# A change to a kernel

A Trainium2 kernel in Tile for eight cores. Each change is traced through the code before it is run; then its result is given, and at the end why.

## The reference

~~~python
import jax, jax.numpy as jnp
from jax import lax
import numpy as np
D_MODEL = 1024
BATCH = 1
SEQ = 2048
DEPTH = 1
CHUNK = 64
D_MIX = D_MODEL
HEAD_DIM = 64
N_HEADS_A = 8
N_HEADS_B = 8
D_A = N_HEADS_A * HEAD_DIM
D_B = N_HEADS_B * HEAD_DIM
SG_BLOCK = 128
Q_BLOCK = 128
D_FF = 2816
CONV_W = 3
EPS = 1e-6
D_IN = 2 * D_A + 3 * D_B + N_HEADS_B
kernel_name = "hymba_gmlp_fox_convffn"
def rms_norm(x, g):
    xf = x.astype(jnp.float32)
    y = xf * lax.rsqrt(jnp.mean(xf * xf, axis=-1, keepdims=True) + EPS)
    return (y * g.astype(jnp.float32)).astype(x.dtype)
def spatial_gating(u, v, ln_g, w_s, b_s):
    B, S, _ = u.shape
    n = S // SG_BLOCK
    v = v.reshape(B, n, SG_BLOCK, N_HEADS_A, HEAD_DIM)
    vf = v.astype(jnp.float32)
    mu = jnp.mean(vf, axis=-1, keepdims=True)
    var = jnp.mean(jnp.square(vf - mu), axis=-1, keepdims=True)
    vn = ((vf - mu) * lax.rsqrt(var + EPS) * ln_g.astype(jnp.float32)).astype(u.dtype)
    pos_chunk = jnp.arange(SG_BLOCK) // CHUNK
    mask = pos_chunk[:, None] >= pos_chunk[None, :]
    w = jnp.where(mask[None], w_s, 0).astype(u.dtype)
    mixed = jnp.einsum('hts,bnshd->bnthd', w, vn) + b_s.T.astype(u.dtype)[None, None, :, :, None]
    out = u.reshape(B, n, SG_BLOCK, N_HEADS_A, HEAD_DIM) * mixed
    return out.reshape(B, S, D_A)
def forgetting_attention(q, k, v, f_logit):
    B, S, H, Dh = q.shape
    n = S // Q_BLOCK
    scale = Dh ** -0.5
    c = jnp.cumsum(jax.nn.log_sigmoid(f_logit.astype(jnp.float32)), axis=1)
    c = c.transpose(0, 2, 1)
    qb = q.reshape(B, n, Q_BLOCK, H, Dh).transpose(1, 0, 3, 2, 4)
    cb = c.reshape(B, H, n, Q_BLOCK).transpose(2, 0, 1, 3)
    kpos = jnp.arange(S)
    def block(args):
        i, qi, ci = args
        s = jnp.einsum('bhtd,bshd->bhts', qi, k, preferred_element_type=jnp.float32) * scale
        s = s + ci[..., :, None] - c[:, :, None, :]
        qpos = i * Q_BLOCK + jnp.arange(Q_BLOCK)
        s = jnp.where(kpos[None, :] <= qpos[:, None], s, -jnp.inf)
        p = jax.nn.softmax(s, axis=-1)
        return jnp.einsum('bhts,bshd->bthd', p.astype(v.dtype), v)
    out = lax.map(block, (jnp.arange(n), qb, cb))
    return out.transpose(1, 0, 2, 3, 4).reshape(B, S, H * Dh)
def conv_ffn(h, w_up, w_conv, b_conv, w_down):
    a = h @ w_up
    C = a.shape[-1]
    a = lax.conv_general_dilated(
        a, w_conv[:, None, :].astype(a.dtype), window_strides=(1,),
        padding=[(CONV_W - 1, 0)], dimension_numbers=('NWC', 'WIO', 'NWC'),
        feature_group_count=C) + b_conv.astype(a.dtype)
    g, val = jnp.split(a, 2, axis=-1)
    return (jax.nn.silu(g) * val) @ w_down
def setup_float32(seed: int = 0) -> dict:
    key = jax.random.key(0)
    ks = jax.random.split(key, 14)
    L = DEPTH
    nrm = jax.random.normal
    return {
        "x": nrm(ks[0], (BATCH, SEQ, D_MODEL), jnp.float32),
        "norm_mix_g": 1.0 + 0.02 * nrm(ks[1], (L, D_MODEL), jnp.float32),
        "w_in": nrm(ks[2], (L, D_MODEL, D_IN), jnp.float32) * D_MODEL ** -0.5,
        "f_bias": 3.0 + 0.5 * nrm(ks[3], (L, N_HEADS_B), jnp.float32),
        "sg_ln_g": 1.0 + 0.02 * nrm(ks[4], (L, N_HEADS_A, HEAD_DIM), jnp.float32),
        "sg_w": nrm(ks[5], (L, N_HEADS_A, SG_BLOCK, SG_BLOCK), jnp.float32) * SG_BLOCK ** -0.5,
        "sg_b": 1.0 + 0.1 * nrm(ks[6], (L, N_HEADS_A, SG_BLOCK), jnp.float32),
        "w_out": nrm(ks[7], (L, D_MIX, D_MODEL), jnp.float32) * D_MIX ** -0.5,
        "norm_ffn_g": 1.0 + 0.02 * nrm(ks[8], (L, D_MODEL), jnp.float32),
        "w_up": nrm(ks[9], (L, D_MODEL, 2 * D_FF), jnp.float32) * D_MODEL ** -0.5,
        "w_conv": nrm(ks[10], (L, CONV_W, 2 * D_FF), jnp.float32) * CONV_W ** -0.5,
        "b_conv": 0.02 * nrm(ks[11], (L, 2 * D_FF), jnp.float32),
        "w_down": nrm(ks[12], (L, D_FF, D_MODEL), jnp.float32) * D_FF ** -0.5,
        "norm_final_g": 1.0 + 0.02 * nrm(ks[13], (D_MODEL,), jnp.float32),
    }
def reference_float32(x, norm_mix_g, w_in, f_bias, sg_ln_g, sg_w, sg_b, w_out,
              norm_ffn_g, w_up, w_conv, b_conv, w_down, norm_final_g):
    B, S, _ = x.shape
    for l in range(DEPTH):
        h = rms_norm(x, norm_mix_g[l])
        z = h @ w_in[l]
        o = 0
        u_a = jax.nn.gelu(z[..., o:o + D_A], approximate=False); o += D_A
        v_a = jax.nn.gelu(z[..., o:o + D_A], approximate=False); o += D_A
        q_b = z[..., o:o + D_B].reshape(B, S, N_HEADS_B, HEAD_DIM); o += D_B
        k_b = z[..., o:o + D_B].reshape(B, S, N_HEADS_B, HEAD_DIM); o += D_B
        v_b = z[..., o:o + D_B].reshape(B, S, N_HEADS_B, HEAD_DIM); o += D_B
        f_logit = z[..., o:o + N_HEADS_B] + f_bias[l].astype(z.dtype)
        out_a = spatial_gating(u_a, v_a, sg_ln_g[l], sg_w[l], sg_b[l])
        out_b = forgetting_attention(q_b, k_b, v_b, f_logit)
        x = x + jnp.concatenate([out_a, out_b], axis=-1) @ w_out[l]
        x = x + conv_ffn(rms_norm(x, norm_ffn_g[l]), w_up[l], w_conv[l], b_conv[l], w_down[l])
    return rms_norm(x, norm_final_g)
_drawn_inputs = setup_float32
def setup_float32(seed=0):
    import zlib
    import numpy as np
    out = dict(_drawn_inputs(seed))
    spreads = {}
    factors = {'norm_mix_g': 3.347,
     'sg_ln_g': 7.966,
     'norm_ffn_g': 12.255,
     'b_conv': 24.799,
     'norm_final_g': 20.645,
     'sg_b': 2.865}
    for name, (base, spread) in spreads.items():
        noise = np.random.default_rng([zlib.crc32(name.encode()), seed]).standard_normal(out[name].shape)
        drawn = base * np.exp(spread * noise) if base else spread * noise
        out[name] = __import__('jax').numpy.asarray(drawn.astype(out[name].dtype))
    for name, factor in factors.items():
        out[name] = (out[name] * factor).astype(out[name].dtype)
    return out
def setup_inputs():
    return {k: jnp.asarray(v).astype(jnp.bfloat16) for k, v in setup_float32(0).items()}
def reference(**inputs):
    out = reference_float32(**{k: v.astype(jnp.float32) for k, v in inputs.items()})
    return jax.tree.map(lambda v: v.astype(jnp.bfloat16), out)
~~~

## The kernel

This version passes the check below. Parts that the changes do not touch are left out, as marked.

~~~python
import numpy as np
import concourse.bass as bass
from concourse import mybir
from concourse.kernels.custom_comms.operand import get_peer_info
from concourse.libnrt import PhysicalAddress, logical_to_physical_core_id
BF = mybir.dt.bfloat16
F32 = mybir.dt.float32
AF = mybir.ActivationFunctionType
ALU = mybir.AluOpType
AX = mybir.AxisListType
NEG = -1.0e30
EPS = 1e-6
# ... lines 13 to 20 left out
def _kernel(tc, ins, outs):
    nc = tc.nc
    out = outs[0]
    V, S, P, T = nc.vector, nc.scalar, nc.gpsimd, nc.tensor
    SYNC = mybir.DependencyInfo(mybir.DependencyClass.Sync, mybir.DependencyReason.DATA)
    def gate(dma, on):
        tc.add_manual_dep(dma.ins, on.ins.name, SYNC, reason="pace the weight loads")
# ... lines 28 to 30 left out
    big = big_cm.__enter__()
    WO, LATE, X2 = 45056, 45056 + 16384, 45056 + 16384 + 24576
    xs = cpool.tile([128, 2, 1024], BF, name="xs")
    ident = cpool.tile([128, 128], BF, name="ident")
# ... lines 35 to 41 left out
    prm_a = cpool.tile([128, 24], F32, name="prm_a")
    prm_b = cpool.tile([128, 88], F32, name="prm_b")
    prm_c = cpool.tile([128, 88], F32, name="prm_c")
# ... lines 45 to 47 left out
    hm = [[cpool.tile([128, 4, 130], BF, name=f"hm{m}{h}") for h in range(2)] for m in range(2)]
    halo_s = cpool.tile([128, 16], BF, name="halo_s")
    halo_r = cpool.tile([128, 9, 16], BF, name="halo_r")
    w_vf = big.tile([128, 8, 520], BF, name="w_vf", offset=0)
    w_qk = [big.tile([128, 8, 512], BF, name=f"w_qk{w}", offset=8320 + 8192 * w) for w in range(2)]
    w_ua = [big.tile([128, 8, 512], BF, name=f"w_ua{w}", offset=8320 + 16384 + 8192 * w) for w in range(2)]
    PT = [big.tile([128, n * 512], BF, name=f"PT{n}", offset=o) for n, o in ((8, 0), (7, 8192), (6, 15360), (5, 21504))]
    w_dn = [big.tile([128, 2, 1024], BF, name=f"w_dn{c}", offset=4096 * c) for c in range(11)]
# ... lines 56 to 58 left out
    nc.scalar.dma_start(out=prm_in_a[0:8, :], in_=r8(ins["norm_mix_g"][0]))
    nc.scalar.dma_start(out=fb[:], in_=ins["f_bias"][0].partition_broadcast(128))
    for m in range(2):
        nc.sync.dma_start(out=xs[:, m, :], in_=ins["x"][0, m * 128:(m + 1) * 128, :])
    w_in = ins["w_in"][0].rearrange("(k p) c -> p k c", p=128)
    nc.sync.dma_start(out=w_vf[:], in_=w_in[:, :, 2048:2568])
    for w in range(2):
        nc.sync.dma_start(out=w_qk[w][:], in_=w_in[:, :, 1024 + 512 * w:1536 + 512 * w])
    for w in (1, 0):
# ... lines 68 to 81 stand in the diff
        def ps_t(name, dt=F32):
            return bank(7, name, dt)
        prm_in_b = sp.tile([88, 128], BF, name="prm_in_b")
        prm_in_c = sp.tile([88, 128], BF, name="prm_in_c")
# ... lines 86 to 89 left out
        lng = big.tile([128, 512], BF, name="lng", offset=LATE + 20544)
        sgw = big.tile([128, 8, 128], BF, name="sgw", offset=LATE + 21568)
        S.preload_act_table_set("natural_log_exp_and_others")
# ... lines 93 to 101 left out
        P.dma_start(out=sel[:], in_=nc.inline_tensor(sel_np, name="sel_tab")[:, :])
        P.affine_select(out=ident[:], in_=ones[:], pattern=[[-1, 128]], compare_op=ALU.is_equal, fill=0.0, base=0,
                        channel_multiplier=1)
        P.affine_select(out=negtri[:], in_=negone[:], pattern=[[1, 128]], compare_op=ALU.is_ge, fill=0.0, base=0,
                        channel_multiplier=-1)
        wps0 = ps_t("warm_ps")
        def warm_up(n):
            for _ in range(n):
                T.matmul(wps0[:, 0:512], lhsT=warm[:, 0:128], rhs=warm[:], start=True, stop=True)
        warm_up(9)
        nc.sync.dma_start(out=lng[:], in_=ins["sg_ln_g"][0].rearrange("h d -> (h d)").partition_broadcast(128))
        nc.sync.dma_start(out=prm_in_b[0:44, :], in_=r8(ins["w_conv"][0, 0]))
        nc.sync.dma_start(out=prm_in_b[44:88, :], in_=r8(ins["w_conv"][0, 1]))
        nc.sync.dma_start(out=prm_in_c[0:44, :], in_=r8(ins["w_conv"][0, 2]))
        nc.sync.dma_start(out=prm_in_c[44:88, :], in_=r8(ins["b_conv"][0]))
        qT = big.tile([128, 2048], BF, name="qT", offset=LATE)
        kT = big.tile([128, 2048], BF, name="kT", offset=LATE + 4096)
        vr = big.tile([128, 16, 65], BF, name="vr", offset=LATE + 8192)
        q_snd = big.tile([64, 8, 256], BF, name="q_snd", offset=LATE + 10272)
        k_snd = big.tile([64, 8, 256], BF, name="k_snd", offset=LATE + 14368)
        c_snd = sp.tile([24, 256], BF, name="c_snd")
        v_snd = big.tile([128, 8, 2, 65], BF, name="v_snd", offset=LATE + 18464)
        pair = lambda x: float(np.array([x * 0x10001], np.uint32).view(np.float32)[0])
        one2, mone2 = pair(0x3F80), pair(0xBF80)
# ... lines 126 to 132 stand in the diff
        V.memset(mhalf[:], -0.5)
        V.memset(halo_r[:, 0, :], 0.0)
        P.affine_select(out=mask_ts[:], in_=zeros[:], pattern=[[-1, 128]], compare_op=ALU.is_ge, fill=NEG, base=0,
                        channel_multiplier=1)
        P.affine_select(out=mask_st[:], in_=zeros[:], pattern=[[1, 128]], compare_op=ALU.is_ge, fill=NEG, base=0,
                        channel_multiplier=-1)
        P.dma_start(out=sgw[:], in_=ins["sg_w"][0].rearrange("h t s -> t h s"))
        P.dma_start(out=prm_in_a[8:16, :], in_=r8(ins["norm_ffn_g"][0]))
        P.dma_start(out=prm_in_a[16:24, :], in_=ins["sg_b"][0])
# ... lines 142 to 146 left out
        tpa = ps_1("tpa", BF)
        T.transpose(tpa[:, 0:8], prm_in_a[0:8, :], ident[0:8, 0:8])
        S.activation(out=junk[:], in_=xs[:, 0, :], func=AF.Square, accum_out=ss[:, 0:1])
        V.tensor_tensor_reduce(out=xn[:, 1, :], in0=xs[:, 1, :], in1=xs[:, 1, :], scale=1.0, scalar=0.0, op0=ALU.mult,
                               op1=ALU.add, accum_out=ss[:, 1:2])
        S.activation(out=rs[:], in_=ss[:], func=AF.Ln, bias=eps[:], scale=1.0 / 1024)
        S.activation(out=rs[:], in_=rs[:], func=AF.Exp, scale=-0.5)
        warm_up(2)
        tps = []
        for m in range(2):
            V.tensor_scalar(out=xn[:, m, :], in0=xs[:, m, :], scalar1=rs[:, m:m + 1], scalar2=None, op0=ALU.mult)
# ... lines 158 to 162 left out
        V.tensor_copy(out=prm_a[:, 0:8], in_=tpa[:, 0:8])
# ... lines 164 to 184 left out
        V.tensor_tensor(out=fa[:], in0=fps[:, 0:16].rearrange("p (m h) -> p m h", m=2),
                        in1=fb[:].unsqueeze(1).to_broadcast([128, 2, 8]), op=ALU.add)
        S.activation(out=fe[:], in_=fa[:], func=AF.Abs)
        S.activation(out=fe[:], in_=fe[:], func=AF.Exp, scale=-1.0)
        S.activation(out=fe[:], in_=fe[:], func=AF.Ln, bias=1.0)
        V.scalar_tensor_tensor(out=ls[:], in0=fa[:], scalar=0.0, in1=fe[:], op0=ALU.min, op1=ALU.subtract)
# ... lines 191 to 213 left out
        for w, snd in ((0, q_snd), (1, k_snd)):
            scl = 0.125 if w == 0 else 1.0
            for cp in range(2):
                ps = ps_1("qkps")
                for c in range(2):
                    for k in range(8):
                        T.matmul(ps[:, c * 256:(c + 1) * 256],
                                 lhsT=w_qk[w][:, k, (2 * cp + c) * 128:(2 * cp + c + 1) * 128],
                                 rhs=hT[:, k, :], start=(k == 0), stop=(k == 7))
                for e in range(2):
                    src = ps[64 * e:64 * e + 64, :].rearrange("p (c t) -> p c t", c=2)
                    dst = snd[:, 4 * e + 2 * cp:4 * e + 2 * cp + 2, :]
                    if cp == 0:
                        S.activation(out=dst, in_=src, func=AF.Copy, scale=scl)
                    else:
                        V.tensor_scalar(out=dst, in0=src, scalar1=scl, scalar2=None, op0=ALU.mult)
                if w == 0 and cp == 0:
                    decay()
        with tc.collective(replica_groups=GROUPS, shared_outs=[qT[0:64, :], kT[0:64, :], kT[67:70, :], vr[:]], sems=3) as cc:
            s_c, s_qk, s_v = cc.sems
            n_c = cc.remote_dma_broadcast_einops(
                kT[67:70, :].rearrange("p (r t) -> p r t", r=8), c_snd[:], remote_sem=s_c, rearrange="R (S a) t -> S a R t")
            nv = cc.remote_dma_broadcast_einops(
                vr[:].rearrange("p (r m) d -> p r (m d)", r=8), v_snd[:].rearrange("p s m d -> p s (m d)"),
                remote_sem=s_v, rearrange="R p S f -> S p R f")
            n = cc.remote_dma_broadcast_einops(
                qT[0:64, :].rearrange("p (r t) -> p r t", r=8), q_snd[:], remote_sem=s_qk, rearrange="R p S f -> S p R f")
            n += cc.remote_dma_broadcast_einops(
                kT[0:64, :].rearrange("p (r t) -> p r t", r=8), k_snd[:], remote_sem=s_qk, rearrange="R p S f -> S p R f")
# ... lines 243 to 250 stand in the diff
        vn = sp.tile([128, 2, 512], BF, name="vn")
        ua_ps = {}
        def ua(half, dst, m, k0=0, k1=8):
            if k0 == 0:
                ua_ps[half, m] = ps_2("uaps")
            ps = ua_ps[half, m]
            for k in range(k0, k1):
                T.matmul(ps[:, 0:512], lhsT=hT[:, k, m * 128:(m + 1) * 128], rhs=w_ua[half][:, k, :],
                         start=(k == 0), stop=(k == 7))
            if k1 == 8:
                S.activation(out=dst[:, m, :], in_=ps[:, 0:512], func=AF.Gelu)
        hv = lambda t: t[:].rearrange("p m (h d) -> p (m h) d", d=64)
        mu = sp.tile([128, 16], F32, name="mu")
        var = sp.tile([128, 16], F32, name="var")
        wT = sp.tile([128, 8, 128], BF, name="wT")
        pre = sp.tile([128, 8], F32, name="pre")
# ... lines 267 to 272 left out
        P.memset(pre[:], 0.0)
        P.memset(selr[64:70, :], 1.0)
        P.memset(selr[64:67, :], 0.0)
        def offsets():
            V.tensor_copy(out=tot[64:70, :], in_=kT[64:70, :].rearrange("p (r t) -> p r t", r=8)[:, :, 255])
            V.tensor_tensor_scan(out=pre[64:70, 1:8], data0=ones[64:70, 0:7], data1=tot[64:70, 0:7], initial=0.0,
                                 op0=ALU.mult, op1=ALU.add)
            ops = ps_1("ops")
            T.matmul(ops[:, 0:8], lhsT=selr[64:70, :], rhs=pre[64:70, :], start=True, stop=True)
            r3 = slice(64, 67)
            V.tensor_copy(out=oh[r3, :], in_=ops[r3, 0:8])
            V.scalar_tensor_tensor(out=o1[r3, :], in0=oh[r3, :], scalar=sel[r3, 0:1], in1=ops[r3, 0:8], op0=ALU.mult, op1=ALU.add)
            V.tensor_copy(out=om[r3, :], in_=o1[r3, :])
            for e in range(2):
                V.scalar_tensor_tensor(out=ol2[r3, :, e], in0=om[r3, :], scalar=sel[r3, 1:2], in1=o1[r3, :],
# ... lines 288 to 302 stand in the diff
        def sg_gain(x):
# ... lines 304 to 329 stand in the diff
        def p1_chunk(g, i, b0, b1):
            if g not in pm_of:
                pm_of[g] = sp.tile([128, 2, 4], F32, name="pm", tag="pm", bufs=3)
            ps = ps_1("p1")
            n = (b1 - b0) * 128
            diag = b1 == i + 1
            T.matmul(ps[:, 0:n], lhsT=qT[:, i * 128:(i + 1) * 128], rhs=kT[:, b0 * 128:b1 * 128], start=True, stop=not diag)
            if diag:
                T.matmul(ps[:, n - 128:n], lhsT=ident[:], rhs=mask_ts[:], start=False, stop=True)
# ... lines 339 to 355 stand in the diff
            ps = p2_of[g, c]
            pt = PT[(7 - g) % 4]
            q0 = g * 256
            n = 512 * h
            for b in range(4 * c + 2 * h, 4 * c + 2 * h + 2):
                diag = b >= 2 * g
                w = 128 if b == 2 * g + 1 else 256
                T.matmul(ps[:, n:n + w], lhsT=kT[:, b * 128:(b + 1) * 128], rhs=qT[:, q0 + 256 - w:q0 + 256],
                         start=True, stop=not diag)
                if diag:
                    T.matmul(ps[:, n:n + 128], lhsT=ident[:], rhs=mask_st[:], start=False, stop=True)
                n += w
            if h == 1 or 4 * c + 2 == 2 * g + 2:
# ... lines 369 to 379 stand in the diff
                o0 = b * 256 + (il * 128 if b < 2 * g + 1 else 0)
                T.matmul(ov[:, il * 65:il * 65 + 65], lhsT=pt[:, o0:o0 + 128], rhs=vr[:, b, :], start=(b == 0), stop=(b == i))
        def pv_rec(g):
            rec_of[g] = sp.tile([128, 2], F32, name="rec", tag="rec", bufs=2)
            V.reciprocal(out=rec_of[g][:], in_=ov_of[g][:, 0:130].rearrange("p (i d) -> p i d", i=2)[:, :, 64])
        def pv_norm(g):
            if g > 3:
                for il in range(2):
                    S.activation(out=o_snd[:, 2 * g + il, :], in_=ov_of[g][:, il * 65:il * 65 + 64], func=AF.Copy,
                                 scale=rec_of[g][:, il:il + 1])
            else:
                V.tensor_tensor(out=o_snd[:, 2 * g:2 * g + 2, :],
                                in0=ov_of[g][:, 0:130].rearrange("p (i d) -> p i d", i=2)[:, :, 0:64],
                                in1=rec_of[g][:].unsqueeze(2).to_broadcast([128, 2, 64]), op=ALU.mult)
        def attention(extra):
            p1 = [(g, i, b0, min(b0 + 4, i + 1)) for g in range(7, -1, -1) for i in (2 * g, 2 * g + 1) for b0 in range(0, i + 1, 4)]
            p2 = [(g, c, h) for g in range(7, -1, -1) for c in range((2 * g + 5) // 4) for h in range(2) if 4 * c + 2 * h < 2 * g + 2]
            pv = [(g, il, b0, min(b0 + 4, 2 * g + il + 1)) for g in range(7, -1, -1) for il in range(2)
                  for b0 in range(0, 2 * g + il + 1, 4)]
            pe = dve = act = pool = 0.0
            a_free, b_free = [0.0, 0.0, 0.0], [0.0, 0.0]
            ready_q, ready_p, normed, ov_at, later = {}, {}, {8: 0.0}, {}, []
            left = lambda lst, g: sum(1 for x in lst if x[0] == g)
# ... lines 403 to 409 stand in the diff
                    cand.append((min(a_free) + hop, 1))
                if p2:
                    g, c, h = p2[0]
                    if h:
                        t = 0.0
                    elif g in ready_q and (g > 3 or not left(pv, g + 4)):
                        t = max(ready_q[g], min(b_free) + hop)
                    else:
                        t = INF
# ... lines 419 to 434 stand in the diff
                    k = min(now)
# ... lines 436 to 450 stand in the diff
                    g, i, b0, b1 = p1.pop(0)
                    n = (b1 - b0) * 128
                    pe += n * 0.52 + (66 if b1 == i + 1 else 0)
                    x = a_free.index(min(a_free))
                    dve = max(dve, pe + hop) + 67 + 1.042 * n
                    a_free[x] = dve
                    p1_chunk(g, i, b0, b1)
# ... lines 458 to 464 stand in the diff
                            mixed.append(x)
# ... lines 466 to 481 stand in the diff
                        dve += tv
                elif k == 3:
                    g, c, h = p2.pop(0)
                    if h == 0:
                        bx = b_free.index(min(b_free))
                        b_free[bx] = INF
                    n = p2_half(g, c, h)
                    pe += (2 * 133) if 4 * c + 2 * h < 2 * g else 4 * 66 + 66
                    if n:
                        act = max(act, pe + hop) + 52 + n / 1.2
                        b_free[bx] = act
                    if not left(p2, g):
# ... lines 494 to 502 stand in the diff
                        def rec(t, g=g):
                            nonlocal dve
                            pv_rec(g)
                            dve = max(dve, t) + 77
                            later.append((dve + hop, lambda t, g=g: norm(t, g)))
                        def norm(t, g):
                            nonlocal act, dve
                            pv_norm(g)
                            if g > 3:
                                act = max(act, t) + 400
# ... lines 513 to 527 stand in the diff
        wps = {}
        def proj(m, nn, k0, k1):
            c = slice(nn * 512, nn * 512 + 512)
# ... lines 531 to 541 stand in the diff
                T.matmul(mx[:, h * 128:(h + 1) * 128], lhsT=wT[:, 4 * hh + h, :],
                         rhs=vn[:, :, 64 * (4 * hh + h):64 * (4 * hh + h) + 64], start=True, stop=True)
            for h4 in range(4):
                h = 4 * hh + h4
                V.scalar_tensor_tensor(
                    out=outa[:, :, 64 * h:64 * h + 64], in0=mx[:, h4 * 128:(h4 + 1) * 128].rearrange("p (m d) -> p m d", m=2),
                    scalar=prm_a[:, 16 + h:17 + h], in1=u[:, :, 64 * h:64 * h + 64], op0=ALU.add, op1=ALU.mult)
        def sg_out():
            tp = ps_1("tpo", BF)
            for m in range(2):
                for k in range(4):
                    T.transpose(tp[:, m * 512 + k * 128:m * 512 + (k + 1) * 128], outa[:, m, k * 128:(k + 1) * 128], ident[:])
            for m in range(2):
                V.tensor_copy(out=mix_s[:, m].rearrange("p k t -> p (k t)"), in_=tp[:, m * 512:m * 512 + 512])
        def ex(f, pe_cost, dve_cost):
            f()
            return pe_cost, dve_cost
        def u_part(x):
            ua(0, u, x // 4, 2 * (x % 4), 2 * (x % 4) + 2)
# ... lines 561 to 575 stand in the diff
        up_g = ins["w_up"][0].rearrange("(k p) (a c) -> p k a c", p=128, a=2)
        dn = ins["w_down"][0].rearrange("(j p) c -> p j c", p=128)
        wo = ins["w_out"][0].rearrange("(k p) c -> p k c", p=128)
        early = [(w_out[:, 2 * h:2 * h + 2, :], wo[:, 2 * h:2 * h + 2, :]) for h in range(2)]
        wb = ins["w_out"][0, 512:1024, :].rearrange("(j s e d) c -> e s d j c", s=2, e=2, d=64)
# ... lines 581 to 585 left out
        def load_early():
            total = sum(cst for cst, _ in reduces)
            acc, marks = 0, []
            for cst, r in reduces:
                marks.append((acc / total, r))
                acc += cst
# ... lines 592 to 598 stand in the diff
        with tc.collective(replica_groups=GROUPS, shared_outs=[o_rcv[:]], sems=1) as cc:
            (s_o,) = cc.sems
            n = cc.remote_dma_broadcast_einops(
                o_rcv[:], o_snd[:].rearrange("p (s m) d -> p s m d", s=8), remote_sem=s_o, rearrange="R p S m d -> S p m R d")
# ... lines 603 to 609 stand in the diff
            if nn == 0:
                P.tensor_scalar(out=ss2[m][0][:], in0=ss2[m][0][:], scalar1=EPS, scalar2=None, op0=ALU.add)
            else:
# ... lines 613 to 619 stand in the diff
                tph[m, h] = bank(((5, 6), (2, 7))[m][h], "tph", BF)
# ... lines 621 to 632 stand in the diff
                T.transpose(tpo[m][:, k * 128:(k + 1) * 128], o_rcv[:, m, 2 * k:2 * k + 2, :].rearrange("p r d -> p (r d)"), ident[:])
        arrive = V.tensor_copy(out=mix_o[1][:].rearrange("p k t -> p (k t)"), in_=tpo[1][:, 0:512])
        S.copy(out=mix_o[0][:].rearrange("p k t -> p (k t)"), in_=tpo[0][:, 0:512])
        for m in (1, 0):
            for nn in range(2):
                proj(m, nn, 4, 8)
# ... lines 639 to 641 left out
        normed(1)
# ... lines 643 to 645 left out
        normed(0)
        for h in range(2):
            P.tensor_copy(out=halo_s[:, 8 * h:8 * h + 8].rearrange("p (k t) -> p k t", k=4), in_=hm[1][h][:, :, 128:130])
        with tc.collective(replica_groups=GROUPS, shared_outs=[halo_r[:]], sems=1) as cc:
            (s_h,) = cc.sems
            n = cc.remote_dma_broadcast_einops(halo_r[:, 1:9, :], halo_s[:], remote_sem=s_h, repeat="R p f -> S p R f")
            cc.wait_inc(s_h, n, acquire=[halo_r[:]])
        dns = [(w_dn[c][:], dn[:, 2 * c:2 * c + 2, :]) for c in range(11)]
        nc.sync.dma_start(out=gfin[:], in_=ins["norm_final_g"][:].partition_broadcast(128))
# ... lines 655 to 658 left out
        for li, (dst, src) in enumerate(late):
            d = nc.sync.dma_start(out=dst, in_=src)
# ... lines 661 to 664 left out
    def to_first(cc, pieces):
        for arm in tc.SwitchCoreId([mybir.EngineType.Pool]):
# ... lines 667 to 669 left out
            if rank:
                info = get_peer_info(arm.pa, core(0))
                for sem, dst, src in pieces:
                    cc.remote_dma(dst[:, rank - 1, :], src, remote_sem=sem, pid=info.peer_pid,
                                  routing_id=info.peer_routing_id, dma_engine_mask=info.peer_dma_mask)
            else:
                total = sum(bin(get_peer_info(core(r), core(0)).peer_dma_mask).count("1") for r in range(1, 8))
                cc.wait_entry_barrier(synchronizes=[dst for _, dst, _ in pieces])
                for sem, dst, _ in pieces:
                    cc.wait_inc(sem, total, acquire=[dst])
    with tc.sbuf_pool(name="ffn", bufs=1, reuse_waits="tile") as fp:
        accs = {}
        ups_n = [0]
        acts = {}
        def up_mm(ps, m, j, a, c0, c1):
# ... lines 685 to 692 stand in the diff
                ups_n[0] += 1
                pss.append(ps)
                for lo in ([0] if between is None else [2]):
                    up_mm(ps, m, j, a, lo, 130)
            if between is not None:
                between()
                for a in range(2):
                    up_mm(pss[a], m, j, a, 0, 2)
            for a in range(2):
                ps = pss[a]
                c = a * NJ + j
                y = fp.tile([128, 128], F32, name=f"y{a}", tag=f"y{a}", bufs=3)
                S.activation(out=y[:], in_=ps[:, 2:130], func=AF.Identity, bias=prm_c[:, 44 + c:45 + c], scale=prm_c[:, c:c + 1])
                V.scalar_tensor_tensor(out=y[:], in0=ps[:, 1:129], scalar=prm_b[:, 44 + c:45 + c], in1=y[:],
                                       op0=ALU.mult, op1=ALU.add)
                z = fp.tile([128, 128], BF if a else F32, name=f"z{a}", tag=f"z{a}", bufs=3)
                V.scalar_tensor_tensor(out=z[:], in0=ps[:, 0:128], scalar=prm_b[:, c:c + 1], in1=y[:], op0=ALU.mult, op1=ALU.add)
                zs.append(z)
            return zs
        def gate_up(m, j, zs):
            sg = fp.tile([128, 128], BF, name="sg", tag="sg", bufs=3)
            S.activation(out=sg[:], in_=zs[0][:], func=AF.Silu)
            at = fp.tile([128, 128], BF, name="at", tag="at", bufs=9)
            P.tensor_tensor(out=at[:], in0=sg[:], in1=zs[1][:], op=ALU.mult)
            acts[m, j] = at
# ... lines 718 to 723 left out
        def finish(m):
# ... lines 725 to 734 left out
            def add(i):
# ... lines 736 to 742 left out
            def scale():
# ... lines 744 to 746 left out
            def mul(i):
# ... lines 748 to 751 left out
                else:
                    V.scalar_tensor_tensor(out=y[:, q(i)], in0=x3[:, q(i)], scalar=sm[:, 0:1], in1=gfin[:, q(i)],
                                           op0=ALU.mult, op1=ALU.mult)
# ... lines 755 to 769 left out
            if last:
                return [f(add, 0), f(square, 0), f(gain, 0, 1), f(bias, 0), f(add, 1), f(square, 1), scale, f(mul, 0, 2, 1, 3), send]
            pcs = [f(add, 0)] + [lambda i=i: (add(i), square(i - 1), gain(i - 1)) for i in range(1, 4)]
            return pcs + [lambda: (square(3), gain(3), bias(0)), scale] + [f(mul, i) for i in range(4)] + [send]
        def halo():
            for h in range(2):
                V.tensor_copy(out=hm[0][h][:, :, 0:2],
                              in_=halo_r[:, :, 8 * h:8 * h + 8].rearrange("p r f -> p r f")[:, bass.ds(pid, 1), :].rearrange("p r (k t) -> p (r k) t", k=4))
# ... lines 778 to 785 stand in the diff
        fcc_cm = tc.collective(replica_groups=GROUPS, shared_outs=[o_last[:], o_first[:]], sems=5)
# ... lines 787 to 801 stand in the diff
                done = True
# ... lines 803 to 808 stand in the diff
        for f in finish(0):
            f()
        fcc_cm.__exit__(None, None, None)
# ... lines 812 to 814 left out
~~~

## The check

Each version is built for the chip and then run in the instruction-level simulator with its race detector on. The run must end, and the outputs must be finite and agree with the reference within bounds. A version can fail by a data race, a semaphore race, a deadlock, NaN or inf, wrong values, a read of memory that it has not written, or a refusal by the build. The simulator fills memory that was never written with NaN and refuses most reads of bytes that still belong to an earlier tile. Tile gives a tile its slot at its first write; tiles of one tag take their slots in the order in which the code first writes them, while other ready work may be reordered; a deadlock over slots is found when the kernel is built.

## Change 1, to the kernel above

~~~diff
--- before.py
+++ after.py
@@ -68,14 +68,14 @@
         nc.sync.dma_start(out=w_ua[w][:], in_=w_in[:, :, 512 * w:512 * w + 512])
     pp_cm = tc.psum_pool(name="ps", bufs=1)
     pp = pp_cm.__enter__()
-    turn = {"n": 0, "A": 0, "B": 0}
+    turn = {"n": 0, "A": 0, "B": 0, "mod": 3}
     def bank(b, name, dt=F32, n=1):
         turn["n"] += 1
         return pp.tile([128, (512 if dt == F32 else 1024) * n], dt, name=f"{name}_{turn['n']}", offset=2048 * b)
     with tc.sbuf_pool(name="st1", bufs=1) as sp:
         def ps_1(name, dt=F32):
             turn["A"] += 1
-            return bank((turn["A"] - 1) % 3, name, dt)
+            return bank((turn["A"] - 1) % turn["mod"], name, dt)
         def ps_2(name, dt=F32):
             turn["B"] += 1
             return bank(3 + 2 * ((turn["B"] - 1) % 2), name, dt, 2)
@@ -126,7 +126,7 @@
         P.memset(kT[64:128, :].bitcast(F32), 0.0)
         P.memset(qT[64:128, :].bitcast(F32), 0.0)
         P.memset(qT[64:70, :].bitcast(F32), one2)
-        P.memset(kT[96:98, :].bitcast(F32), mone2)
+        P.memset(kT[96:97, :].bitcast(F32), mone2)
         P.memset(v_snd[:, :, :, 64:65], 1.0)
         zeros = sp.tile([128, 128], BF, name="zeros")
         V.memset(zeros[:], 0.0)
@@ -243,8 +243,8 @@
             cc.wait_inc(s_c, n_c, acquire=[kT[67:70, :]])
             cc.wait_inc(s_qk, n, acquire=[qT[0:64, :], kT[0:64, :]])
             cc.wait_inc(s_v, nv, acquire=[vr[:]])
-        nm3 = sp.tile([128, 16, 32], BF, name="nm3")
-        P.memset(nm3[:], 0.0)
+        nmz = sp.tile([128, 16, 98], BF, name="nmz")
+        P.memset(nmz[:].rearrange("p i c -> p (i c)").bitcast(F32), 0.0)
         u = sp.tile([128, 2, 512], BF, name="u")
         va = big.tile([128, 2, 512], F32, name="va", offset=X2)
         cen = big.tile([128, 2, 512], F32, name="cen", offset=X2 + 4096)
@@ -288,15 +288,19 @@
                                        op0=ALU.mult, op1=ALU.add)
             V.tensor_copy(out=kT[r3, :].bitcast(F32).rearrange("p (r t) -> p r t", r=8),
                           in_=ol2[r3].rearrange("p r e -> p (r e)").bitcast(F32).unsqueeze(2).to_broadcast([3, 8, 128]))
-        def sg_mu(m):
-            V.tensor_reduce(out=mu[:, 8 * m:8 * m + 8], in_=hv(va)[:, 8 * m:8 * m + 8, :], axis=AX.X, op=ALU.add)
+        part = big.tile([128, 16, 32], F32, name="part", offset=33792)
+        def head_sums(dst):
+            src, w = hv(va), 32
+            while w > 1:
+                P.tensor_tensor(out=part[:, :, 0:w], in0=src[:, :, 0:w], in1=src[:, :, w:2 * w], op=ALU.add)
+                src, w = part, w // 2
+            P.tensor_tensor(out=dst[:], in0=part[:, :, 0], in1=part[:, :, 1], op=ALU.add)
         ua(1, va, 0)
         offsets()
         ua(1, va, 1)
-        sg_mu(0)
         def sg_cen():
-            sg_mu(1)
-            V.tensor_scalar(out=mu[:], in0=mu[:], scalar1=1.0 / 64, scalar2=None, op0=ALU.mult)
+            head_sums(mu)
+            P.tensor_scalar(out=mu[:], in0=mu[:], scalar1=1.0 / 64, scalar2=None, op0=ALU.mult)
             P.tensor_tensor(out=hv(cen), in0=hv(va), in1=mu[:].unsqueeze(2).to_broadcast([128, 16, 64]), op=ALU.subtract)
         def sg_sq():
             S.activation(out=va[:], in_=cen[:], func=AF.Square)
@@ -304,26 +308,25 @@
             m, c = x // 2, slice(256 * (x % 2), 256 * (x % 2) + 256)
             P.tensor_tensor(out=cen[:, m, c], in0=cen[:, m, c], in1=lng[:, c], op=ALU.mult)
         def sg_var():
-            V.tensor_reduce(out=var[:], in_=hv(va), axis=AX.X, op=ALU.add)
+            head_sums(var)
         def sg_vn():
             S.activation(out=var[:], in_=var[:], func=AF.Ln, bias=eps[:], scale=1.0 / 64)
             S.activation(out=var[:], in_=var[:], func=AF.Exp, scale=-0.5)
-        def sg_vn2():
-            V.tensor_tensor(out=hv(vn), in0=hv(cen), in1=var[:].unsqueeze(2).to_broadcast([128, 16, 64]), op=ALU.mult)
+            P.tensor_tensor(out=hv(vn), in0=hv(cen), in1=var[:].unsqueeze(2).to_broadcast([128, 16, 64]), op=ALU.mult)
         def sg_wT():
             tpw = ps_1("tpw", BF)
             for h in range(8):
                 T.transpose(tpw[:, h * 128:(h + 1) * 128], sgw[:, h, :], ident[:])
-            V.tensor_copy(out=wT[:].rearrange("p h t -> p (h t)"), in_=tpw[:])
+            S.copy(out=wT[:].rearrange("p h t -> p (h t)"), in_=tpw[:])
             P.memset(wT[64:128, :, 0:64], 0.0)
         def conv_prm():
             tpb = ps_1("tpb", BF)
             T.transpose(tpb[:, 0:88], prm_in_b[:], ident[0:88, 0:88])
             T.transpose(tpb[:, 128:216], prm_in_c[:], ident[0:88, 0:88])
             T.transpose(tpb[:, 256:280], prm_in_a[:], ident[0:24, 0:24])
-            V.tensor_copy(out=prm_a[:, 8:24], in_=tpb[:, 264:280])
-            V.tensor_copy(out=prm_b[:], in_=tpb[:, 0:88])
-            V.tensor_copy(out=prm_c[:], in_=tpb[:, 128:216])
+            S.copy(out=prm_a[:, 8:24], in_=tpb[:, 264:280])
+            S.copy(out=prm_b[:], in_=tpb[:, 0:88])
+            S.copy(out=prm_c[:], in_=tpb[:, 128:216])
         o_snd = sp.tile([128, 16, 64], BF, name="o_snd")
         reduces = []
         pm_of, ov_of, rec_of, p2_of = {}, {}, {}, {}
@@ -339,17 +342,12 @@
             r = V.tensor_reduce(out=pm_of[g][:, i % 2, b0 // 4:b0 // 4 + 1], in_=ps[:, 0:n], axis=AX.X, op=ALU.max)
             reduces.append((n, r))
         def p1_max(g):
-            nc_ = g // 2 + 1
-            nm = sp.tile([128, 2], F32, name="nm", tag="nm", bufs=2)
-            V.tensor_reduce(out=nm[:], in_=pm_of[g][:, :, 0:nc_], axis=AX.X, op=ALU.max)
-            P.tensor_copy(out=nm3[:, 2 * g:2 * g + 2, 0], in_=nm[:])
-            P.tensor_tensor(out=nm3[:, 2 * g:2 * g + 2, 1], in0=nm[:], in1=nm3[:, 2 * g:2 * g + 2, 0], op=ALU.subtract)
+            V.tensor_reduce(out=nmz[:, 2 * g:2 * g + 2, 96], in_=pm_of[g][:, :, 0:g // 2 + 1], axis=AX.X, op=ALU.max)
         def rowmax(g):
-            tr = sp.tile([128, 2, 32], BF, name="tr", tag="tr", bufs=2)
-            V.transpose(out=tr[:], in_=nm3[:, 2 * g:2 * g + 2, :])
-            rows = qT[96:98, g * 256:(g + 1) * 256].rearrange("p (i q r) -> p i q r", i=2, q=4)
-            for q in range(4):
-                P.tensor_copy(out=rows[:, :, q, :], in_=tr[32 * q:32 * q + 2, :, :])
+            tr = ps_1("tr")
+            for il in range(2):
+                T.matmul(tr[0:97, il * 128:il * 128 + 128], lhsT=nmz[:, 2 * g + il, 0:97], rhs=ident[:], start=True, stop=True)
+            S.copy(out=qT[96:97, g * 256:(g + 1) * 256], in_=tr[96:97, 0:256])
         def p2_half(g, c, h):
             if h == 0:
                 p2_of[g, c] = ps_2("p2")
@@ -369,11 +367,13 @@
                 S.activation(out=pt[:, c * 1024:c * 1024 + n], in_=ps[:, 0:n], func=AF.Exp)
                 return n
             return 0
-        in_t = lambda g: g > 3 or g == 1
+        in_t = lambda g: g > 3 or g in (0, 2)
         def pv_part(g, il, b0, b1):
             pt = PT[(7 - g) % 4]
             if g not in ov_of:
-                ov_of[g] = ps_t("ov") if in_t(g) else ps_1("ov") if g else bank(2, "ov")
+                ov_of[g] = bank(7 if in_t(g) else 2, "ov")
+                if g == 3:
+                    turn["mod"] = 2
             ov = ov_of[g]
             i = 2 * g + il
             for b in range(b0, b1):
@@ -403,7 +403,7 @@
             hop = 110
             INF = 1e12
             mixed = []
-            done_pre = False
+            fill = extra["fill"]
             while p1 or p2 or pv:
                 cand = []
                 if p1:
@@ -419,16 +419,14 @@
                     cand.append((t, 3))
                 if pv:
                     g = pv[0][0]
-                    if g not in ready_p or (not in_t(g) and g not in ov_at and p1):
+                    if g not in ready_p or (g <= 3 and p1):
                         t = INF
-                    elif g == 1:
-                        t = max(ready_p[g], normed[4])
-                    elif g == 0:
-                        t = max(ready_p[g], a_free[2] + hop if g not in ov_at else 0.0)
-                    elif g <= 3:
-                        t = max(ready_p[g], min(a_free) + hop if g not in ov_at else 0.0)
+                    elif g > 3:
+                        t = max(ready_p[g], normed[g + 1]) if g + 1 in normed else INF
                     else:
-                        t = max(ready_p[g], normed[g + 1]) if g in ready_p and g + 1 in normed else INF
+                        t = max([ready_p[g]] + [normed[x] for x in (g + 2,) if x in normed and x < 8]) if g == 3 or g + 2 in normed else INF
+                        if g == 3 and g not in ov_at:
+                            t = max(t, a_free[2] + hop)
                     cand.append((t, 2))
                 now = [k for t, k in cand if t <= pe]
                 if now:
@@ -436,15 +434,15 @@
                 else:
                     t, k = min(cand + [(x[0], 9) for x in later])
                     assert t < INF
-                    pe = max(pe, t)
+                    pe0, pe = pe, max(pe, t)
                 for it in sorted([x for x in later if x[0] <= pe], key=lambda x: x[0]):
                     later.remove(it)
                     it[1](it[0])
-                if not done_pre and not p1 and not p2 and len(mixed) == 3 and (2 in ov_at or not left(pv, 2)):
-                    done_pre = True
-                    extra["pre"]()
-                    pe += 2640
-                    continue
+                if not now and len(mixed) == 3 and fill and turn["mod"] == 2:
+                    while fill and pe0 + 263 <= t + 100:
+                        fill.pop(0)()
+                        pe0 += 263
+                    pe = max(pe, pe0)
                 if k == 9:
                     continue
                 if k == 1:
@@ -458,7 +456,7 @@
                     lf = left(p1, g)
                     if not lf:
                         p1_max(g)
-                        dve += 210
+                        dve += 80
                         def mix(t, x):
                             nonlocal pe, dve
                             extra["mix", x]()
@@ -466,16 +464,17 @@
                             pe = max(pe, t) + (270 if x < 2 else 540)
                             dve = max(dve, pe + hop) + (1100 if x < 2 else 700)
                         def move(t, g=g):
-                            nonlocal dve
+                            nonlocal pe, act
                             rowmax(g)
-                            dve = max(dve, t) + 140
-                            ready_q[g] = dve + 950
+                            pe = max(pe, t) + 132
+                            x = a_free.index(min(a_free))
+                            act = max(act, pe + hop) + 264
+                            a_free[x] = act
+                            ready_q[g] = act + hop
                             if g == 0:
-                                dve += 1200
-                                extra["vn"]()
                                 for x in range(3):
-                                    later.append((dve + 300 + 1200 * x, lambda t, x=x: mix(t, x)))
-                        later.append((dve + 550, move))
+                                    later.append((dve + 100 + 1200 * x, lambda t, x=x: mix(t, x)))
+                        later.append((dve + hop, move))
                     if (g, lf) in extra:
                         tp, tv = extra[g, lf]()
                         pe += tp
@@ -494,9 +493,9 @@
                         ready_p[g] = act + hop
                 else:
                     g, il, b0, b1 = pv.pop(0)
-                    if not in_t(g) and g not in ov_at:
-                        ov_at[g] = a_free.index(min(a_free)) if g else 2
-                        a_free[ov_at[g]] = INF
+                    if g == 3:
+                        ov_at[g] = 2
+                        a_free[2] = INF
                     pv_part(g, il, b0, b1)
                     pe += (b1 - b0) * 34
                     if not left(pv, g):
@@ -513,15 +512,14 @@
                                 normed[g] = act + hop
                             else:
                                 dve = max(dve, t) + 210
-                                if g != 1:
-                                    a_free[ov_at[g]] = dve
+                                normed[g] = dve + hop
                         later.append((pe + hop, rec))
             while later:
                 it = min(later, key=lambda x: x[0])
                 later.remove(it)
                 it[1](it[0])
-            if not done_pre:
-                extra["pre"]()
+            for f in fill:
+                f()
         outa = sp.tile([128, 2, 512], BF, name="outa")
         mix_s = sp.tile([128, 2, 4, 128], BF, name="mix_s")
         mix_o = [sp.tile([128, 4, 128], BF, name=f"mix_o{m}") for m in range(2)]
@@ -531,11 +529,14 @@
             for k in range(k0, k1):
                 T.matmul(wps[m, nn][:], lhsT=mix_s[:, m, k, :] if k < 4 else mix_o[m][:, k - 4, :], rhs=w_out[:, k, c],
                          start=False, stop=(k == 7))
-        def pre(m):
-            for nn in range(2):
+        def pre(m, nn, k):
+            if k < 0:
+                if (m, nn) == (1, 0):
+                    load_early()
                 wps[m, nn] = bank((3, 0)[m] + nn, "wps")
                 T.matmul(wps[m, nn][:], lhsT=ident[:], rhs=xs[:, m, nn * 512:nn * 512 + 512], start=True, stop=False)
-                proj(m, nn, 0, 4)
+            else:
+                proj(m, nn, k, k + 1)
         def sg_mix(hh):
             mx = ps_1("mx")
             for h in range(4):
@@ -561,15 +562,14 @@
             if x == 7:
                 S.preload_act_table_set("natural_log_exp_and_others")
         extra = {(7, 7 - x): lambda x=x: ex(lambda: u_part(x), 530, 0) for x in range(8)}
-        extra[7, 6] = lambda: (sg_cen(), ex(lambda: u_part(1), 530, 700))[1]
-        extra[7, 1] = lambda: (sg_sq(), ex(lambda: u_part(6), 530, 0))[1]
-        for x, at in enumerate(((6, 6), (6, 2), (5, 4), (5, 0))):
+        sg_cen()
+        extra[6, 6] = lambda: ex(sg_sq, 0, 0)
+        for x, at in enumerate(((6, 5), (6, 4), (6, 3), (6, 2))):
             extra[at] = lambda x=x: ex(lambda: sg_gain(x), 0, 0)
-        extra[5, 2] = lambda: ex(sg_wT, 530, 600)
-        extra[4, 2] = lambda: ex(conv_prm, 150, 400)
-        extra[3, 2] = lambda: ex(sg_var, 0, 1200)
-        extra[2, 1] = lambda: ex(sg_vn, 0, 0)
-        extra["vn"] = sg_vn2
+        extra[5, 4] = lambda: ex(sg_wT, 530, 0)
+        extra[4, 2] = lambda: ex(conv_prm, 150, 0)
+        extra[6, 1] = lambda: ex(sg_var, 0, 0)
+        extra[4, 5] = lambda: ex(sg_vn, 0, 0)
         extra["mix", 0] = lambda: sg_mix(0)
         extra["mix", 1] = lambda: sg_mix(1)
         extra["mix", 2] = lambda: sg_out()
@@ -592,7 +592,7 @@
             for li, (dst, src) in enumerate(early):
                 d = nc.sync.dma_start(out=dst, in_=src)
                 gate(d, [r for f, r in marks if f <= 0.85 * li / len(early)][-1])
-        extra["pre"] = lambda: (load_early(), pre(1))
+        extra["fill"] = [lambda nn=nn, k=k: pre(1, nn, k) for nn in range(2) for k in range(-1, 4)]
         attention(extra)
         S.preload_act_table_set("silu_and_others")
         o_rcv = sp.tile([128, 2, 8, 64], BF, name="o_rcv")
@@ -603,7 +603,9 @@
             cc.wait_inc(s_o, n, acquire=[o_rcv[:]])
         ss2 = [[sp.tile([128, 1], F32, name=f"ss2{m}{h}") for h in range(2)] for m in range(2)]
         rs2 = [sp.tile([128, 1], F32, name=f"rs2{m}") for m in range(2)]
-        xm = [[sp.tile([128, 512], BF, name=f"xm{m}{h}") for h in range(2)] for m in range(2)]
+        gffn = sp.tile([128, 512], BF, name="gffn")
+        P.dma_start(out=gffn[:], in_=ins["norm_ffn_g"][0, 0:512].partition_broadcast(128))
+        xm = [[big.tile([128, 512], BF, name=f"xm{m}{h}", offset=40960 + 1024 * (2 * m + h)) for h in range(2)] for m in range(2)]
         tph = {}
         def square(m, nn):
             S.activation(out=junk[:, 0:512], in_=wps[m, nn][:], func=AF.Square, scale=1.0 / 32, accum_out=ss2[m][nn][:])
@@ -613,7 +615,7 @@
                 P.tensor_tensor(out=ss2[m][0][:], in0=ss2[m][0][:], in1=ss2[m][1][:], op=ALU.add)
                 P.tensor_tensor(out=rs2[m][:], in0=ss2[m][0][:], in1=mhalf[:, 0:1], op=ALU.pow)
         def normed(m):
-            V.tensor_scalar(out=xm[m][0][:], in0=wps[m, 0][:], scalar1=rs2[m][:, 0:1], scalar2=None, op0=ALU.mult)
+            V.scalar_tensor_tensor(out=xm[m][0][:], in0=wps[m, 0][:], scalar=rs2[m][:, 0:1], in1=gffn[:], op0=ALU.mult, op1=ALU.mult)
             S.activation(out=xm[m][1][:], in_=wps[m, 1][:], func=AF.Copy, scale=rs2[m][:, 0:1])
         def flip(m):
             for h in range(2):
@@ -621,12 +623,12 @@
                 for k in range(4):
                     T.transpose(tph[m, h][:, k * 128:(k + 1) * 128], xm[m][h][:, k * 128:(k + 1) * 128], ident[:])
         def gained(m):
-            V.tensor_tensor(out=hm[m][0][:, :, 2:130], in0=tph[m, 0][:, 0:512].rearrange("p (k t) -> p k t", k=4),
-                            in1=prm_a[:, 8:12].unsqueeze(2).to_broadcast([128, 4, 128]), op=ALU.mult)
-            for k in range(4):
-                S.activation(out=hm[m][1][:, k, 2:130], in_=tph[m, 1][:, k * 128:(k + 1) * 128], func=AF.Copy,
-                             scale=prm_a[:, 12 + k:13 + k])
-        pre(0)
+            S.copy(out=hm[m][0][:, :, 2:130], in_=tph[m, 0][:, 0:512].rearrange("p (k t) -> p k t", k=4))
+            V.tensor_tensor(out=hm[m][1][:, :, 2:130], in0=tph[m, 1][:, 0:512].rearrange("p (k t) -> p k t", k=4),
+                            in1=prm_a[:, 12:16].unsqueeze(2).to_broadcast([128, 4, 128]), op=ALU.mult)
+        for nn in range(2):
+            for k in range(-1, 4):
+                pre(0, nn, k)
         tpo = [bank((6, 5)[m], "tpo2", BF) for m in range(2)]
         for m in (1, 0):
             for k in range(4):
@@ -685,8 +687,10 @@
             for k in range(8):
                 T.matmul(ps[:, c0:c1], lhsT=w_up[j // 2][:, k, a, (j % 2) * 128:(j % 2) * 128 + 128],
                          rhs=hm[m][k // 4][:, k % 4, c0:c1], start=(k == 0), stop=(k == 7))
-        def up(m, j, between=None):
+        def up(m, j, between=None, prev=None):
             zs = []
+            if prev is not None:
+                gate_up(*prev)
             pss = []
             for a in range(2):
                 ps = bank((2, 7, 5, 6)[ups_n[0] % 4], "up")
@@ -778,8 +782,8 @@
         def first_half():
             flip(0)
             gained(0)
-            V.tensor_copy(out=hm[1][0][:, :, 0:2], in_=hm[0][0][:, :, 128:130])
-            S.copy(out=hm[1][1][:, :, 0:2], in_=hm[0][1][:, :, 128:130])
+            S.copy(out=hm[1][0][:, :, 0:2], in_=hm[0][0][:, :, 128:130])
+            V.tensor_copy(out=hm[1][1][:, :, 0:2], in_=hm[0][1][:, :, 128:130])
         def keep(m, nn):
             S.copy(out=x2[:, m, nn * 512:nn * 512 + 512], in_=wps[m, nn][:])
         o_first = fp.tile([128, 7, 1024], BF, name="o_first")
@@ -787,15 +791,15 @@
         fcc = fcc_cm.__enter__()
         steps = [(m, j) for m in (1, 0) for j in range(NJ)]
         pend, done = [], False
-        nd = 0
+        nd, prev = 0, None
         for x, (m, j) in enumerate(steps):
             if x == NJ - 6:
                 halo()
-            zs = up(m, j, None if x else first_half)
-            while nd <= x - 2 - x // 10:
+            zs = up(m, j, None if x else first_half, prev)
+            while nd <= x - 3 - x // 11:
                 down(*steps[nd])
                 nd += 1
-            gate_up(m, j, zs)
+            prev = (m, j, zs)
             if x < 4:
                 keep((1, 1, 0, 0)[x], x % 2)
             if nd >= NJ and not done:
@@ -803,6 +807,7 @@
                 pend = finish(1)
             if pend:
                 pend.pop(0)()
+        gate_up(*prev)
         while nd < len(steps):
             down(*steps[nd])
             nd += 1
~~~

### Trace

1. Hunks in order.
 - `turn` gains `mod`, the modulus of `ps_1` (banks 0-2, later 0-1).
 - `kT[96:97]` holds -1, formerly `96:98`.
 - `nm3` becomes `nmz` [128,16,98] BF.
 - `part` [128,16,32] F32 is new at big offset 33792; `head_sums` on P replaces the V add reductions.
 - `sg_vn` absorbs the P multiply; `sg_wT` and `conv_prm` evacuate on S.
 - `p1_max` reduces straight into `nmz[..., 96]`; `rowmax` uses PE and S through a `ps_1` tile.
 - `in_t`/`pv_part` place ov in bank 7 (g>3, 2, 0) or bank 2 (3, 1).
 - The attention planner's conditions change, and `fill` replaces `pre`.
 - `extra` keys are remapped.
 - `gffn` is new; `xm` moves into big at 40960; the engines of `gained` and the halo copies change.
 - `gate_up` is delayed one step; the `down` lag changes.

2. `head_sums` by hand. w=32: `part[0:32] = va[0:32]+va[32:64]`. w=16, 8, 4, 2 then fold in place, each output covering exactly in0. After w=2, w is 1 and the loop ends; `dst = part[:,:,0]+part[:,:,1]`, shape [128,16]. All 64 terms are summed. Operands are SBUF F32, legal on GpSimd, and every read stays in its own partitions, so no Q7 core reads another's data.

3. Does `part` trample live bytes? It spans 33792..35840. `w_ua[1]` spans 8320+16384+8192=32896..41088. Its last readers are the matmuls of `ua(1, va, 1)`, traced before `sg_cen()`, where `part` is first written. `w_ua[0]` ends at 32896 and the last PT at 26624. `w_dn[8]` (32768..36864) is loaded after the last `head_sums`. Tile's release waits order these.

4. Order of the gating chain. g=7 and g=6 have 8 chunks each (lf 7..0); g=5 and g=4 have 6 each (5..0). Hence (6,6) square, (6,5..2) gain, (6,1) var, (5,4) wT, (4,5) vn and (4,2) conv all occur. The square reads `cen` before gain rewrites it; var reads the squares in `va`; vn reads gained `cen` and var. The mixes come after g=0. Overridden `extra[7,6]` and `extra[7,1]` disappear, so the comprehension's `u_part(1)` and `u_part(6)` remain. No step is lost.

5. Row maximum. `nmz` holds 16*98=1568 BF elements = 784 F32, so the memset view is whole. `out = lhsT.T @ ident` with lhsT [128,97] gives `tr[c,t]=nmz[t,c]`; columns 0..95 are memset, column 96 comes from the reduce. Row 96 is read by S at start partition 96 and written to `qT[96:97]`, 256 columns. Two start=True matmuls share a bank on disjoint columns; neither accumulates later, so clearing bits harms nothing. The operand sizes are legal.

6. Is one BF maximum enough, where two parts were used before? `qT[96]` times -1 shifts every key's score of a query equally, and `vr` column 64 supplies the denominator from the same `pt`. The shift cancels. The size matters only for range: cumulative log-sigmoid near 1000 gives a BF rounding error of a few units, so exp reaches about e^4 at worst. BF and F32 hold that. Rows 97 of `kT` and `qT` are zero from the memsets of 64:128, so no stale -1 or NaN enters p1 or p2. P1 of block g reads row 96 before `rowmax(g)` writes it; that write-after-read is on tracked ranges.

7. The reduce now writes BF. It is a maximum, not an accumulation; rounding a maximum loses no sum. The builder's precise test is not printed, which leaves some doubt only.

8. PSUM banks. `turn["mod"]` becomes 2 at the first `pv_part(3)`, which `g <= 3 and p1` holds back until p1 is empty. Bank 2's earlier `ps_1` tiles have all readers already traced, as each user evacuates at once. Remaining `ps_1` users (tr, mx, tpo) use 0-1. Bank 7 hands over 7,6,5,4,2,0, each requiring `normed` of the predecessor; bank 2 hands over 3 to 1 through `normed[3]`. `norm` calls `pv_norm` before setting that entry, so readers are traced before the next writer.

9. Can `fill` collide with `ps_1`? `pre(1, nn, -1)` takes banks 0 and 1. It needs `len(mixed) == 3`; mixes are queued by `move` of g=0, the last rowmax, so tr, mx and tpo have all been traced. P2 lives in 3-6 and ov in 2 and 7. `wps` accumulates with start=False in banks no other group opens. `load_early` runs once, at (1,0,-1), before the first `proj` reads `w_out`, and all `reduces` exist by then. Leftover `fill` runs after the loop, so nothing is skipped or doubled.

10. Does `assert t < INF` trip? p2 of g<=3 needs pv of g+4 drained; pv 7..4 chain on `normed` from 8 downward and never wait for p1. pv 3 needs p1 empty and `a_free[2]`, finite until pv 3 itself sets INF. While that INF stands, `a_free.index(min(a_free))` picks 0 or 1. p1 is empty then. A next event always exists.

11. `xm` at 40960..45056 overlaps `w_ua[1]`'s tail (dead) and `w_dn[10]` (40960..45056). The late loads are traced before `first_half` calls `flip(0)`, which reads `xm[0]`. `xm` is written first, so `w_dn[10]` waits for the release after `flip(0)`. Does `flip(0)` need anything behind that DMA on SYNC? It needs `xm[0]`, `ident` and banks 5 and 6; the PE work ahead of it needs `w_up[0]`. The order of `late` is left out, but `w_dn[10]` is first needed by `down` at j=20, about x=25. No printed cycle appears.

12. `normed(1)`/`normed(0)`: `scalar_tensor_tensor` has one PSUM tensor input and SBUF `gffn`, within VectorE's limit of one PSUM tensor input as the Trainium skill's PSUM page states. `gffn` covers channels 0..511 before the transpose, so h=0 needs only a copy; h=1 uses `prm_a[:,12:16]`, k=4..7. Gains are applied once each.

13. sp space: +2112 (nmz) +1024 (gffn) -4096 (xm) -256 (tr), so smaller.

14. FFN lag. `gate_up(prev)` is traced at the head of `up(x)`, before z of x; tags with 3 slots suffice. Downs reach x-3-x//11, while acts exist to x-1. At x=43, 0..36 are down before the body, leaving 37..42: six of nine slots. The final `gate_up(*prev)` precedes the last downs. `finish(1)` starts at x=26 (26-3-2=21, nd=22), leaving 18 pops for its 11 or fewer pieces.

15. No certain fault stands. The riskiest new access is `xm` under `w_dn[10]`, closed by first-write order plus the release after `T.transpose(tph[m, h]...)`; next is the BF maximum, closed by the common row shift. The forecast is that the version passes.

Verdict before the run: it passes the check (chance of passing: 79 in 100).

### Result

The version passed the check.

## Why change 1 passed

A near version gave wrong values:

~~~text
AssertionError: relative error 5.398396e-01 > 2e-2
assert 0.5398395530250621 < 0.02
~~~

From that version to this one:

~~~diff
--- before.py
+++ after.py
@@ -564,6 +564,6 @@
         extra = {(7, 7 - x): lambda x=x: ex(lambda: u_part(x), 530, 0) for x in range(8)}
         sg_cen()
-        extra[6, 5] = lambda: ex(sg_sq, 0, 0)
-        for x, at in enumerate(((6, 6), (6, 4), (6, 3), (6, 2))):
+        extra[6, 6] = lambda: ex(sg_sq, 0, 0)
+        for x, at in enumerate(((6, 5), (6, 4), (6, 3), (6, 2))):
             extra[at] = lambda x=x: ex(lambda: sg_gain(x), 0, 0)
         extra[5, 4] = lambda: ex(sg_wT, 530, 0)
~~~

The easiest break is the order inside the spatial-gating norm. `sg_sq` squares `cen` into `va`, `sg_gain` overwrites `cen` with `cen * lng`, and `sg_var` later sums `va`. The square must read `cen` before any gain. Only the keys fix this: a hook runs when `(g, lf)` is in `extra`, with `lf = left(p1, g)` taken after `p1.pop(0)`, so `lf` falls, 7 to 0 for g=6. In the passing version `extra[6, 6]` holds `sg_sq` and the gains follow at (6, 5) to (6, 2).

The near version put `sg_sq` at (6, 5) and gain x=0 at (6, 6). That gain covers `cen[:, 0, 0:256]`: heads 0 to 3 of the first 128 of each core's 256 tokens. Their squares then contain the gain. `sg_ln_g` is near 7.966, so the variance is about 63 times too large and the normalised values lose nearly the whole gain. The other three quarters were squared before their gains.

Tile keeps the traced order as a dependency, so nothing races; the result is finite and wrong, as `relative error 5.398396e-01 > 2e-2` shows. The two versions differ only in these keys, which pins the cause. The deciding rule comes from the code and the reference, which takes `var` before multiplying by `ln_g`. A chip would compute the same traced order, likely just as wrong; not run.

The trace in hindsight. The forecast was right. Step 4 decided it: it ran the keys in falling order and stated that "The square reads `cen` before gain rewrites it", exactly the line the near version breaks. The pass settles, for the build and simulator, step 7's doubt over a BF maximum from `V.tensor_reduce` and the space and deadlock questions. Step 6's "cumulative log-sigmoid near 1000" was an estimate, not derived from printed numbers; the outputs stayed in bounds. Step 11 rested partly on the left-out order of `late`, as it said; the result shows no deadlock there.

To carry over. When in-place stages are dispatched from a table keyed by a count, work out whether the count rises or falls, then list the stages in firing order and check that each reader of the old contents runs before the stage that overwrites them.
